# A change to a kernel

A Trainium2 kernel in Tile. Each change is traced through the code before it is run; then its result is given, and at the end why.

## The inputs

From the reference program:

~~~python
D_MODEL = 1024
BATCH = 1
SEQ = 128
DEPTH = 1
DEC_BATCH = 1
DEC_SEQ = 512
PAST_LEN = 128
GRID_W = 64
N_DIR = 2
D_LRU = 1024
LRU_HEADS = 16
LRU_BLOCK = D_LRU // LRU_HEADS
CONV_W = 4
LRU_C = 8.0
D_S5 = 512
S5_GROUP = 16
S5_GROUPS = D_S5 // S5_GROUP
S5_STATE = 64
D_FF = 2816
EPS = 1e-6
kernel_name = "hybrid_rglru_s5_diffusion_step"
~~~

## The kernel

This version passes the check below. Parts that the changes do not touch are left out, as marked.

~~~python
import math
from collections import deque
from contextlib import ExitStack
import concourse.bass as bass
import concourse.tile as tile
from concourse import mybir
from concourse.masks import make_identity
from concourse._compat import with_exitstack
F32 = mybir.dt.float32
F32R = mybir.dt.float32r
AF = mybir.ActivationFunctionType
ALU = mybir.AluOpType
PSUM = bass.MemoryType.PSUM
DRAM = bass.MemoryType.DRAM
D = 1024
KD = D // 128
NP = 128
NS = 512
T = NP + NS
HT = T // 2
TW = 648
TS = T + 2
GRID_W = 64
NCH = 81
# ... lines 25 to 33 left out
def hybrid_step_kernel(ctx: ExitStack, tc: tile.TileContext, A, y_prompt, y_sample, o_lru, o_re, o_im):
    nc = tc.nc
    PE, ACT, DVE, POOL, SP = nc.tensor, nc.scalar, nc.vector, nc.gpsimd, nc.sync
    ctx.enter_context(tc.manual_schedule())
    cp = ctx.enter_context(tc.tile_pool(name="const", bufs=1, side="left"))
    wp = ctx.enter_context(tc.tile_pool(name="weights", bufs=3, side="left"))
    hp = ctx.enter_context(tc.tile_pool(name="hn", bufs=2, side="left"))
    tp = ctx.enter_context(tc.tile_pool(name="tok", bufs=20, side="left"))
    psm = tc.tile_pool(name="ps", bufs=4, space=PSUM)
    ps = psm.__enter__()
    dp = ctx.enter_context(tc.tile_pool(name="dram", bufs=1, space=DRAM))
    def tt(out, a, b, op, eng=None):
        (eng or DVE).tensor_tensor(out=out, in0=a, in1=b, op=op)
    def act(out, in_, func, **kw):
        ACT.activation(out=out, in_=in_, func=func, **kw)
    def mm(out, lhsT, rhs, start, stop):
        PE.matmul(out, lhsT=lhsT, rhs=rhs, start=start, stop=stop, skip_group_check=True)
    def psq(name):
        return ps.tile([128, 1024], F32, tag="q", name=name)
    def ttile(name, shape=(128, TW), dt=F32, pool=None):
        return (pool or tp).tile(list(shape), dt, tag="t", name=name)
    bg = deque()
    credit = [0.0]
    def bg_run(us=1e9, upto=None):
        credit[0] = us if upto or us > 1e8 else credit[0] + us
        while bg and credit[0] > 0:
            if upto and upto not in [job for _, job in bg]:
                break
            cost, job = bg.popleft()
            if callable(job):
                job()
            credit[0] -= cost
        if upto or not bg:
            credit[0] = 0.0
    def bg_mark(name):
        bg.append((0.0, name))
    def dump(name, ap):
        if name in DBG:
            SP.dma_start(out=DBG[name], in_=ap)
# ... lines 73 to 76 left out
    def transpose(out, in_):
        k = in_.shape[0]
        PE.transpose(out, in_, ident[0:k, 0:k])
    def warm(func):
        act(cp.tile([128, 2], F32, tag="shift", bufs=2, name="warm")[:, 0:1], halfpi, func)
    def keep_busy(n, src=None):
        q = psq("busy")
        src = ident if src is None else src
        for _ in range(n):
            transpose(q[0:src.shape[-1], 0:128], src)
    units = []
    state = {"fetched": 0, "split": 0, "cap": 2}
    def unit(src, shape, split=True):
        units.append({"src": src, "shape": list(shape), "split": split})
        return len(units) - 1
    def fetch_to(n):
        while state["fetched"] < min(n, state["cap"]):
            u = units[state["fetched"]]
            pool, tag, bufs = u.get("rawpool", (wp, "raw", 4))
            u["raw"] = pool.tile(u["shape"], F32, tag=tag, bufs=bufs, name="raw")
            SP.dma_start(out=u["raw"], in_=u["src"])
            state["fetched"] += 1
    def split_next(eng=None, lo_eng=None, late=None):
        while state["split"] < len(units):
            i = state["split"]
            u = units[i]
            state["split"] += 1
            if not u["split"]:
                continue
            fetch_to(i + 1)
            pool, bufs = u.get("pool", (wp, 3))
            u["hi"] = pool.tile(u["shape"], F32R, tag="wh", bufs=bufs, name="wh")
            u["lo"] = pool.tile(u["shape"], F32R, tag="wl", bufs=bufs, name="wl")
            if eng is None:
                act(u["hi"], u["raw"], AF.Copy)
            else:
                eng.tensor_copy(out=u["hi"], in_=u["raw"])
            if late is None:
                tt(u["lo"], u["raw"], u["hi"], ALU.subtract, lo_eng)
            else:
                late.append(lambda: tt(u["lo"], u["raw"], u["hi"], ALU.subtract))
            fetch_to(i + 5)
            return True
        return False
    def use(i, ahead=2, eng=None):
        while True:
# ... lines 123 to 127 left out
            split_next(eng)
        return units[i]["hi"], units[i]["lo"]
    def split_act(hi, lo, src, hi_eng="act", lo_eng=None):
        if hi_eng == "act":
            act(hi, src, AF.Copy)
        else:
            hi_eng.tensor_copy(out=hi, in_=src)
        tt(lo, src, hi, ALU.subtract, lo_eng)
    def mtile(q, w, x, ks, first=True, last=True, halves=(0, 1), ht=HT):
        n = len(ks)
        for a, k in enumerate(ks):
            wh, wl = w[a]
            xh, xl = x[k]
            for b, (ww, xx) in enumerate(((wh, xh), (wh, xl), (wl, xh))):
# ... lines 142 to 148 left out
    def colmajor(w, c0, n=128):
        return w[:, c0:c0 + n].rearrange("(k p) c -> p k c", p=128)
    w_in, w_gate, w_mod = A["w_in"][0], A["w_gate"][0], A["w_mod"][0]
    w_plru, w_ps5, w_out = A["w_proj_lru"][0], A["w_proj_s5"][0], A["w_out"][0]
    w_ffi, w_ffo, w_glu = A["w_ff_in"][0], A["w_ff_out"][0], A["s5_w_glu"][0]
    U_XS = [unit(colmajor(w_in, 2048 + m * 128), (128, KD, 128)) for m in range(4)]
    U_G, U_MOD = [], {1: [], 2: []}
    def mod_units(g, k):
        for a in range(2):
            c0 = g * 2048 + a * 1024
            U_MOD[g].append(unit(w_mod[k * 128:(k + 1) * 128, c0:c0 + 1024], (128, 1024), split=False))
    GO = [m for m in range(16) if m != 7] + [7]
    for m in range(15):
        U_G.append(unit(colmajor(w_gate, GO[m] * 128), (128, KD, 128)))
        if 6 <= m < 14:
            mod_units(1, m - 6)
    U_XA, U_GA = [], []
    U_GLU = None
    for c in range(0, 8, 2):
        for j in range(2):
            U_XA.append(unit(colmajor(w_in, (c + j) * 128), (128, KD, 128)))
        for j in range(2):
            U_GA.append(unit(colmajor(w_in, 1024 + (c + j) * 128), (128, KD, 128)))
# ... lines 172 to 182 stand in the diff
            mod_units(2, m - 2)
        if m < 8:
            U_PL.append(unit(colmajor(w_plru, m * 128), (128, KD, 128)))
        else:
            U_WO.append(unit(w_out[(m - 8) * 128:(m - 7) * 128, :], (128, 1024)))
    U_FI = []
    for m in range(KFF):
        U_FI.append([unit(colmajor(w_ffi, c), (128, KD, 128), split=m < 2) for c in (m * 128, DFF + m * 128)])
    U_FO = [[unit(w_ffo[b * 256:(b + 1) * 256, h * 512:(h + 1) * 512].rearrange("(k p) c -> p k c", p=128),
                  (128, 2, 512)) for b in range(KFF // 2)] for h in range(2)]
    s5p = tc.tile_pool(name="s5", bufs=1, side="right")
    s5 = s5p.__enter__()
    stp = tc.tile_pool(name="start", bufs=1, side="right")
    st = stp.__enter__()
    crow = ttile("crow")[0:16, 0:128]
    SP.dma_start(out=crow[0:8], in_=A["c_ctx"].rearrange("(k p) -> k p", p=128))
    SP.dma_start(out=crow[8:16], in_=A["c"][0].rearrange("(k p) -> k p", p=128))
    lr = st.tile([64, N5], F32, name="lr")
    li = st.tile([64, N5], F32, name="li")
    ldt = st.tile([64, 1], F32, name="ldt")
    ACT.dma_start(out=ldt, in_=A["s5_log_dt"][0].rearrange("d (g o) -> (d g) o", o=1))
    ACT.dma_start(out=lr, in_=A["s5_a_re"][0].rearrange("d g p -> (d g) p"))
    ACT.dma_start(out=li, in_=A["s5_a_im"][0].rearrange("d g p -> (d g) p"))
    def htile(name, dt, n):
        return hp.tile([128, KD * TS], dt, tag="H", name=name)[:, 0:n]
    xall = htile("xall", F32, 5 * D).rearrange("p (i c) -> p i c", i=5)
    ball = htile("ball", F32, 5 * D)
# ... lines 210 to 217 stand in the diff
    POOL.dma_start(out=brow[48:56], in_=A["g_pre_mix"][0].rearrange("(k p) -> k p", p=128))
    VOFF = {}
    off = 0
    DVE.memset(vrow, 0.0)
    for name, n in (("g_pre_ffn", 8), ("conv_w", 32), ("conv_b", 8), ("s5_d", 4),
                    ("s5_b_glu", 4), ("b_gate", 16), ("lru_b_r", 16), ("lru_b_i", 16), ("lru_lambda", 16)):
        src = A[name][0]
        if len(src.shape) == 2:
            src = src.rearrange("a (k p) -> (a k) p", p=128)
        else:
            src = src.rearrange("(k p) -> k p", p=128)
        POOL.dma_start(out=vrow[off:off + n], in_=src)
        VOFF[name] = off
        off += n
    POOL.dma_start(out=srow, in_=A["state_lru"][0, 0].rearrange("d (k p) -> (d k) p", p=128))
    POOL.dma_start(out=h0row[0:32], in_=A["state_s5_re"][0, 0].rearrange("d (g a) p -> (d g) (a p)", a=2))
    POOL.dma_start(out=h0row[32:64], in_=A["state_s5_im"][0, 0].rearrange("d (g a) p -> (d g) (a p)", a=2))
    wm = {}
    def wm_load(a, k, tag):
        t = wp.tile([128, 1024], F32, tag=tag, bufs=4 if tag == "raw" else 3, name="wm")
        SP.dma_start(out=t, in_=w_mod[k * 128:(k + 1) * 128, a * 1024:(a + 1) * 1024])
        wm[a, k] = t
    for k, tag in enumerate(("raw", "raw", "wh", "wl", "wh", "wl", "wh", "wl")):
# ... lines 241 to 245 left out
    act(ct_, crow, AF.Tanh, scale=0.5)
    DVE.scalar_tensor_tensor(out=ct_, in0=ct_, scalar=1.0, in1=crow, op0=ALU.add, op1=ALU.mult)
    q = psq("q_c")
    transpose(q[:, 0:16], ct_)
    DVE.tensor_scalar(out=cst[:, :, 0:2], in0=q[:, 0:16].rearrange("p (s k) -> p k s", s=2), scalar1=0.5,
                      scalar2=None, op0=ALU.mult)
    dt = st.tile([64, 1], F32, name="dt")
    act(dt, ldt, AF.Exp)
    rr = st.tile([64, 12, N5], F32, name="rr")
    (R_LRD, R_LID, R_N, R_RED, R_SIN, R_COS, R_MAG, R_ARE, R_AIM, R_DEN, R_T, R_U) = range(12)
    def R(i):
        return rr[:, i, :]
    DVE.tensor_scalar(out=R(R_LRD), in0=lr, scalar1=dt, scalar2=None, op0=ALU.mult)
    act(R(R_MAG), R(R_LRD), AF.Exp)
# ... lines 260 to 275 stand in the diff
                      op0=ALU.mult, op1=ALU.add)
    DVE.tensor_scalar(out=R(R_N), in0=R(R_N), scalar1=-MAGIC, scalar2=None, op0=ALU.add)
    prev = R(R_LID)
    for cw in (6.28125, 1.9350051879882812e-3, 3.0199159819567e-7):
        DVE.scalar_tensor_tensor(out=R(R_RED), in0=R(R_N), scalar=-cw, in1=prev, op0=ALU.mult, op1=ALU.add)
        prev = R(R_RED)
    PIF = 3.1415925
    DVE.tensor_scalar(out=R(R_RED), in0=R(R_RED), scalar1=PIF, scalar2=-PIF, op0=ALU.min, op1=ALU.max)
    ss = st.tile([128, 16], F32, name="ss")
    q = psq("junk")
    for i0, i1 in ((0, 2), (2, 4), (4, 5)):
# ... lines 287 to 292 stand in the diff
        for i in range(i0, i1):
            DVE.tensor_scalar(out=xall[:, i], in0=xall[:, i], scalar1=ss[:, 8 + i:9 + i], scalar2=None, op0=ALU.mult)
    act(R(R_SIN), R(R_RED), AF.Sin)
    act(R(R_T), R(R_RED), AF.Abs)
    act(R(R_COS), R(R_T), AF.Sin, scale=-1.0, bias=halfpi[0:64])
    dup = st.tile([64, 4, 2, N5], F32, name="dup")
    def rows_factor():
        tt(R(R_DEN), lr, lr, ALU.mult)
        tt(R(R_U), li, li, ALU.mult)
        tt(R(R_DEN), R(R_DEN), R(R_U), ALU.add)
        DVE.reciprocal(out=R(R_DEN), in_=R(R_DEN))
        tt(R(R_ARE), R(R_MAG), R(R_COS), ALU.mult)
        tt(R(R_AIM), R(R_MAG), R(R_SIN), ALU.mult)
        DVE.tensor_scalar(out=R(R_N), in0=R(R_ARE), scalar1=-1.0, scalar2=None, op0=ALU.add)
        tt(R(R_T), R(R_N), lr, ALU.mult)
        tt(R(R_U), R(R_AIM), li, ALU.mult)
        tt(R(R_T), R(R_T), R(R_U), ALU.add)
        tt(R(R_MAG), R(R_T), R(R_DEN), ALU.mult)
        tt(R(R_T), R(R_AIM), lr, ALU.mult)
        tt(R(R_U), R(R_N), li, ALU.mult)
        tt(R(R_T), R(R_T), R(R_U), ALU.subtract)
        tt(R(R_COS), R(R_T), R(R_DEN), ALU.mult)
        for i, src in enumerate((R_ARE, R_AIM, R_MAG, R_COS)):
            DVE.tensor_copy(out=dup[:, i], in_=R(src).unsqueeze(1).to_broadcast([64, 2, N5]))
# ... lines 317 to 326 left out
        DVE.tensor_scalar(out=dst[:, 0, :], in0=src, scalar1=-1.0, scalar2=None, op0=ALU.mult)
        DVE.tensor_copy(out=dst[:, 1, :], in_=src)
# ... lines 329 to 335 left out
        DVE.tensor_scalar(out=FIS[0:64], in0=FST[0:64, 1, 0:64], scalar1=-1.0, scalar2=None, op0=ALU.mult)
        DVE.tensor_copy(out=FIS[64:128], in_=FST[64:128, 1, 0:64])
# ... lines 338 to 343 left out
    def bn_make(d):
        t = ttile(f"bn{d}")[:, 0:512].rearrange("p (r g h) -> p r g h", r=2, h=H5)
        v = [B2[i][d].rearrange("p (g a) h -> p g a h", a=2) for i in range(2)]
        DVE.tensor_copy(out=t[0:64, 0], in_=v[0][0:64, :, 0, :])
        DVE.tensor_copy(out=t[64:128, 0], in_=v[1][64:128, :, 1, :])
        DVE.tensor_copy(out=t[0:64, 1], in_=v[1][0:64, :, 0, :])
        DVE.tensor_copy(out=t[64:128, 1], in_=v[0][64:128, :, 1, :])
        bn.append(t)
# ... lines 352 to 363 left out
    def bb_make(d):
# ... lines 365 to 367 left out
        tt(o, B2[0][d], FST[:, 0, s].unsqueeze(2).to_broadcast([128, 32, H5]), ALU.mult)
        tt(t, B2[1][d], FIS[:, s].unsqueeze(2).to_broadcast([128, 32, H5]), ALU.mult)
        tt(o, o, t, ALU.add)
    def powers(lo_, n):
# ... lines 372 to 378 left out
        tt(r_o, t0, t1, ALU.subtract)
# ... lines 380 to 382 left out
    bg.append((2.5, tables))
    for d in range(2):
        bg.append((1.2, lambda d=d: bn_make(d)))
        bg.append((2.1, lambda d=d: cmul(d, gslot(d, 0), bn[d], FST[:, 0, 64:96], FX)))
        for k in range(1, 8):
            bg.append((2.1, lambda d=d, k=k: cmul(d, gslot(d, k), gslot(d, k - 1), PR[:, 1, 64:96], AX[:, 0])))
        bg_mark(f"G{d}")
    for lo_, n in ((1, 1), (2, 2), (4, 4)):
        bg.append((1.0 + 0.7 * n, lambda lo_=lo_, n=n: powers(lo_, n)))
    def step_factor():
        re, im = PR[:, 8, 64:96], PI[:, 8, 64:96]
        signed_pair(AX[:, 1], im)
        for o, v in ((MX[:, 0, 0], re), (MX[:, 0, 1], AX[:, 1, 0]), (MX[:, 1, 0], im), (MX[:, 1, 1], re)):
            DVE.tensor_copy(out=o, in_=v)
    bg.append((1.2, step_factor))
    V = cp.tile([128, 128], F32, name="V")
    h0 = cp.tile([128, 16], F32, name="h0")
    bmt = cp.tile([128, 56], F32, name="bmt")
    s0 = s5.tile([128, 2, 32], F32, name="s0")
    def vec(name, i):
        o = VOFF[name] + i
        return V[:, o:o + 1]
    modT = cp.tile([128, 3, 4, 4, 2], F32, name="modT")
    mod0 = cp.tile([128, 2, KD, 2], F32, name="mod0")
    def mod0_step(a, k, q):
# ... lines 408 to 416 stand in the diff
        tt(mod0[:, a].rearrange("p (j b) s -> p b j s", b=2),
           q2[:, 0:256].rearrange("p (b j s) -> p b j s", b=2, j=4)[:, :, :, 0:2],
           bmt[:, a * 8:a * 8 + 8].rearrange("p (j b) -> p b j", b=2).unsqueeze(3).to_broadcast([128, 2, 4, 2]),
           ALU.add)
    gsc = dp.tile([2, 2, 1024], F32, name="gsc")
    mq = {}
    def mod_step(g, k, w):
        if k == 0:
            mq[g] = psq("q_m")
        for j in range(4):
            mm(mq[g][32 * j:32 * j + 32, 0:512], cst[:, k, :],
               w[j // 2][:, (j % 2) * 512:(j % 2) * 512 + 512], k == 0, k == KD - 1)
    def mod_pre(g):
        bm, gx = ttile("bm")[:, 0:512], ttile("gx")[:, 0:512]
        DVE.memset(bm, 0.0)
        DVE.memset(gx, 0.0)
        j0, nm = ((0, "g_post_mix"), (2, "g_post_ffn"))[g - 1]
        for s in range(2):
            r = 32 * j0 + s
            o = g * 2048 + j0 * 512
            SP.dma_start(out=bm[r:r + 33:32], in_=A["b_mod"][0, o:o + 1024].rearrange("(j c) -> j c", j=2))
            SP.dma_start(out=gx[r:r + 33:32], in_=A[nm][0].rearrange("(j c) -> j c", j=2))
        return bm, gx
    def mod_done(g, pre=None):
        q = mq[g]
        row = ttile("mrow")[:, 0:512]
        act(row, q[:, 0:512], AF.Copy)
        q2 = psq("q_m2")
# ... lines 445 to 449 left out
        if g:
# ... lines 451 to 453 left out
            for j in range(2):
                r = 32 * ((g - 1) * 2 + j)
                SP.dma_start(out=gsc[g - 1, :, j * 512:(j + 1) * 512], in_=gx[r:r + 2])
    def mod_raw(g, k):
        fetch_to(U_MOD[g][2 * k + 1] + 1)
        return [units[U_MOD[g][2 * k + a]]["raw"] for a in range(2)]
    def vec_columns():
        q = psq("q_v")
        transpose(q[:, 0:128], vrow)
        transpose(q[:, 128:144], srow)
        transpose(q[:, 144:200], brow)
        transpose(q[:, 512:576], h0row)
        act(V, q[:, 0:128], AF.Copy)
        act(h0, q[:, 128:144], AF.Copy)
        act(bmt, q[:, 144:200], AF.Copy)
        act(s0, q[:, 512:576].rearrange("p (a b) -> p a b", a=2), AF.Copy)
    def rows_columns():
        q = psq("q_a")
# ... lines 472 to 506 stand in the diff
        gsh, hsh, gsc_, hsc, gn = 1, 1, 2, 0, "g_pre_ffn"
        for jj in range(2):
            DVE.tensor_copy(out=sh[:, i, 4 * jj:4 * jj + 4], in_=modT[:, gsh, :, hsh * 2 + jj, :])
            DVE.scalar_tensor_tensor(
                out=sc[:, i, 4 * jj:4 * jj + 4], in0=modT[:, gsc_, :, hsc * 2 + jj, :], scalar=1.0,
                in1=V[:, VOFF[gn] + 4 * jj:VOFF[gn] + 4 * jj + 4].unsqueeze(2).to_broadcast([128, 4, 2]),
                op0=ALU.add, op1=ALU.mult)
    DVE.scalar_tensor_tensor(
        out=sc[:, 0], in0=mod0[:, 1], scalar=1.0,
        in1=bmt[:, 48:56].unsqueeze(2).to_broadcast([128, KD, 2]),
        op0=ALU.add, op1=ALU.mult)
    late[0]()
    hnh = htile("hnh", F32R, KD * TS).rearrange("p (k t) -> p k t", k=KD)
    hnl = htile("hnl", F32R, KD * TS).rearrange("p (k t) -> p k t", k=KD)
    def hn_make(k):
        t = xnT[k]
        seg = ((0, NP), (NP, T))
        for s, (a, b) in enumerate(seg):
            act(hnh[:, k, a:b], t[:, a:b], AF.Copy, scale=sc[:, 0, k, s:s + 1])
        for s, (a, b) in enumerate(seg):
# ... lines 527 to 535 stand in the diff
    hn = [(hnh[:, k], hnl[:, k]) for k in range(KD)]
    sp = cp.tile([128, 2, 16], F32, name="sp")
    lam = V[:, VOFF["lru_lambda"]:VOFF["lru_lambda"] + 16]
    elam = sp[:, 0]
    def softplus_exp():
        act(elam, lam, AF.Abs)
        act(elam, elam, AF.Exp, scale=-1.0)
    def softplus():
        w16 = ttile("w16")[:, 0:96].rearrange("p (a b) -> p a b", a=6)
        DVE.tensor_scalar(out=w16[:, 1], in0=elam, scalar1=2.0, scalar2=None, op0=ALU.add)
        DVE.reciprocal(out=w16[:, 1], in_=w16[:, 1])
        tt(w16[:, 1], w16[:, 1], elam, ALU.mult)
        tt(w16[:, 2], w16[:, 1], w16[:, 1], ALU.mult)
        DVE.memset(w16[:, 3], 1.0 / 17)
        for n in (15, 13, 11, 9, 7, 5, 3, 1):
# ... lines 551 to 553 left out
        DVE.tensor_scalar(out=w16[:, 4], in0=lam, scalar1=-1.0, scalar2=0.0, op0=ALU.mult, op1=ALU.max)
        DVE.scalar_tensor_tensor(out=w16[:, 5], in0=w16[:, 3], scalar=2.0, in1=w16[:, 4],
                                 op0=ALU.mult, op1=ALU.add)
        DVE.tensor_scalar(out=sp[:, 0], in0=w16[:, 5], scalar1=4.0, scalar2=None, op0=ALU.mult)
        DVE.tensor_scalar(out=sp[:, 1], in0=w16[:, 5], scalar1=-8.0, scalar2=None, op0=ALU.mult)
# ... lines 559 to 561 left out
    def c_tables():
        for i, dst in enumerate((P0, Q0)):
            q = psq("q_cc")
# ... lines 565 to 567 left out
            if i == 0:
                act(dv[0:64], q[0:64], AF.Copy)
                act(dv[64:128], q[64:128], AF.Copy, scale=-1.0)
            else:
                act(dv, q, AF.Copy)
# ... lines 573 to 576 left out
    def shift(q, bias=None, eng=None):
# ... lines 578 to 580 left out
        elif bias is None:
            act(b, q[:, 832:834], AF.Copy)
        else:
            act(b, q[:, 832:834], AF.Identity, bias=bias)
        return b
    def seg_act(out, q, func, b):
        for s, (lo_, hi_) in enumerate(((0, NP), (NP, T))):
            act(out[:, lo_:hi_], q[:, 192 + lo_:192 + hi_], func, bias=b[:, s:s + 1])
    def xs_out(m, q):
        xu = ttile("xu")
        v = xu.rearrange("p (j c) -> p j c", c=NCH)
        DVE.memset(v[:, :, 16:17], 0.0)
        b = shift(q)
        act(v[:, :, 0:16], q[:, 192:320].rearrange("p (c j) -> p j c", j=8), AF.Identity, bias=b[:, 0:1])
        DVE.tensor_scalar(out=v[:, :, 17:81], in0=q[:, 320:832].rearrange("p (j c) -> p j c", j=8),
                          scalar1=b[:, 1:2], scalar2=None, op0=ALU.add)
        SP.dma_start(out=Ud[8 * m:8 * m + 8].rearrange("g h j c -> (g h) (j c)"), in_=xu)
    def u_load(m):
# ... lines 599 to 616 stand in the diff
        SP.dma_start(out=cr[:, :, i, :], in_=A[nm][0].rearrange("d (o g) h p -> (g h) (d o) p", g=8))
# ... lines 618 to 623 stand in the diff
    for m in range(2):
# ... lines 625 to 642 stand in the diff
    stp.__exit__(None, None, None)
    fp = tc.tile_pool(name="scan", bufs=1, side="right")
    fpool = fp.__enter__()
    F = fpool.tile([128, 2, 32, 82], F32, name="F")
    gd = dp.tile([16, 128, T], F32, name="gd")
    def gate_job(m, pool=None):
        q = psq("q_g")
        mtile(q, wblocks(U_G[m]), hn, range(KD))
        g = ttile("gate", pool=pool)
        seg_act(g, q, AF.Sigmoid, shift(q, vec("b_gate", GO[m])))
        if pool is None:
            ACT.dma_start(out=gd[GO[m]], in_=g[:, 0:T])
        return g[:, 0:T]
    def state_stage(d):
        bmt = {}
        def prep(p):
            q = psq("q_bt")
# ... lines 660 to 664 left out
            act(b[:, 0:512], q[:, 0:512], AF.Copy)
# ... lines 666 to 669 left out
        for lo_, n in ((0, 6), (6, 6), (12, 4)):
            q = psq("q_s")
# ... lines 672 to 680 left out
            bg_run(2.6 if n == 6 else 1.6)
            src = q.rearrange("p (r c) -> p r c", r=2)[:, :, 0:n * NCH].rearrange("p r (g c) -> p r g c", c=NCH)
            dst = F[:, :, 16 * d + lo_:16 * d + lo_ + n]
            if d == 0:
                DVE.tensor_copy(out=dst[:, 0, :, 1:82], in_=src[:, 0])
                act(dst[:, 1, :, 1:82], src[:, 1], AF.Copy)
            else:
                for r in range(2):
                    for a, b, o in ((0, 16, 1), (17, 81, 18)):
# ... lines 690 to 692 left out
                        else:
                            act(dv, sv, AF.Copy)
# ... lines 695 to 697 left out
        DVE.tensor_copy(out=F[:, :, :, 17], in_=s0)
# ... lines 699 to 721 left out
    def p_step(d, k, ab):
# ... lines 723 to 726 left out
        tt(Pt[d][:, :, k - 1 if d else 8 - k, :], a, b, ALU.subtract)
# ... lines 728 to 730 left out
    def k_setup():
        POOL.memset(dcol, 0.0)
        for j in range(4):
            POOL.dma_start(out=dcol[32 * j:32 * j + 16],
                           in_=A["s5_d"][0].rearrange("(q j h o) -> j h q o", q=8, j=4, o=1)[j])
# ... lines 736 to 739 left out
    def k_stage(qi):
        q = psq("q_k")
# ... lines 742 to 751 left out
        kt = ttile("kt")[:, 0:240]
        act(kt, q[:, 0:240], AF.Copy)
        ACT.dma_start(out=Kd[4 * qi:4 * qi + 4].rearrange("g p x -> (g p) x"), in_=kt)
    def y_load(ct, half):
        tk = ttile("tk")
        g0 = 8 * ct + 4 * half
        for g in range(4):
            b = Kd[g0 + g, 0:16, 0:8 * H5]
            SP.dma_start(out=tk[:, g * 128:(g + 1) * 128],
                         in_=bass.AP(tensor=b.tensor, offset=b.offset, ap=[[H5, 8]] + list(b.ap)))
        return tk
    k_setup()
    Pt, pab = [], []
    def p_start(d):
# ... lines 766 to 772 stand in the diff
    sg0, sg1 = state_stage(0), state_stage(1)
    bg_run(upto="G0")
    next(sg0)
    bg_run(1.0)
    next(sg0)
    p_start(0)
    for k in range(1, 9):
        bg.append((2.1, lambda k=k: p_step(0, k, pab)))
    for d in range(2):
        bg.append((2.1, lambda d=d: bb_make(d)))
    for m in range(1, 3):
        gate_job(m)
        bg_run(GB)
    bg_run(upto="G1")
    next(sg1)
    gate_job(3)
    bg_run(GB)
# ... lines 790 to 793 left out
    for k in range(1, 9):
        bg.append((2.1, lambda k=k: p_step(1, k, pab)))
    bg_mark("P")
    for c in range(64):
        bg.append((1.6 if c < 16 else 0.9, lambda c=c: scan_step(c)))
    for m in range(4, 14):
        gate_job(m)
        bg_run(GB + (1.6 if m < 12 else 0))
        if m < 12:
            mod_step(1, m - 4, mod_raw(1, m - 4))
        if m >= 10:
            bg_run(upto="P")
            for qi in range(2):
                k_stage(2 * (m - 10) + qi)
            bg_run(3.0)
# ... lines 809 to 811 left out
    bg_run()
    vs, vsh = [], []
    def y_states(ct):
        Hst = []
        for d in range(2):
# ... lines 817 to 819 left out
            for ri in range(2):
                for a in range(2):
                    for (o, n, p0) in (((0, 81, 0),) if d == 0 else ((0, 16, 0), (17, 64, 17))):
# ... lines 823 to 826 left out
                        if (ri + a) % 2:
                            act(dv, sv, AF.Copy)
# ... lines 829 to 832 left out
            Hst.append(h)
        return Hst
    def y_mm(ct, tks, Hst):
        ysb = [ttile(f"ysb{a}") for a in range(2)]
        for half in range(2):
            tk = tks[half]
            g0 = 8 * ct + 4 * half
            q = psq("q_y")
# ... lines 841 to 847 left out
            for a in range(2):
                src = q[0:NCH, 0:512].rearrange("p (g j h) -> p j g h", g=4, j=8)[:, ::-1][:, 4 * a:4 * a + 4]
                dst = ysb[a][0:NCH, 0:512].rearrange("p (j g h) -> p j g h", j=4, g=8)[:, :, 4 * half:4 * half + 4]
                if a:
                    act(dst, src, AF.Copy)
# ... lines 853 to 855 left out
    def y_out(ct, ysb):
        q = psq("q_yt")
# ... lines 858 to 861 left out
        qv = q.rearrange("p (a x) -> p a x", a=2)[:, :, 0:4 * NCH].rearrange("p a (j c) -> p a j c", c=NCH)
        act(v[:, 0:NP].rearrange("p (c a j) -> p a j c", a=2, j=4), qv[:, :, :, 0:16], AF.Gelu_apprx_tanh)
        act(v[:, NP:T].rearrange("p (a j c) -> p a j c", a=2, j=4), qv[:, :, :, 17:81], AF.Gelu_apprx_tanh)
        vs.append(v)
    lows = []
    def low():
        while lows:
            lows.pop(0)()
    lw = []
    def lw_fetch(c):
        for i, nm in enumerate(("lru_w_r", "lru_w_i")):
            for a in range(2):
                SP.dma_start(
                    out=lw[c % 2][64 * a:64 * a + 64].rearrange("p (d i) c -> p d i c", i=2)
                    [:, :, i, 64 * a:64 * a + 64],
                    in_=A[nm][0, :, 2 * c + a].rearrange("d p c -> p d c"))
# ... lines 878 to 880 left out
    def lru_xa(c):
        q = psq("q_xa")
        mtile(q, wblocks(U_XA[c]), hn, range(KD))
        return q
    lps = [tp]
# ... lines 886 to 896 left out
        DVE.tensor_scalar(out=u, in0=x[:, 0:644], scalar1=vec("conv_w", c), scalar2=vec("conv_b", c),
                          op0=ALU.mult, op1=ALU.add)
# ... lines 899 to 902 left out
    def lru_ul(c):
# ... lines 904 to 906 left out
        act(uh, u, AF.Copy)
        tt(ul, u, uh, ALU.subtract)
        fr[c] += (uh, ul)
    def lru_w(c):
        wh = ttile("lwh", dt=F32R, pool=lp)[:, 0:512].rearrange("p (a c) -> p a c", a=4)
        wl = ttile("lwl", dt=F32R, pool=lp)[:, 0:512].rearrange("p (a c) -> p a c", a=4)
        act(wh, lw[c % 2], AF.Copy)
        tt(wl, lw[c % 2], wh, ALU.subtract)
# ... lines 915 to 917 left out
    def lru_ga(c, ahead=2):
        q = psq("q_ga")
        mtile(q, wblocks(U_GA[c], ahead=ahead), hn, range(KD))
        return q
    def lru_gelu(c, q):
        g = ttile("gel")[:, 0:T]
# ... lines 924 to 926 left out
    def lru_gates(c):
        u, uh, ul, wh, wl = fr[c]
        r = {}
        for d, i in DI:
            q = psq("q_gl")
            a = 2 * d + i
            for b, (ww, xx) in enumerate(((wh, uh), (wl, uh), (wh, ul))):
# ... lines 934 to 936 left out
            t = ttile("ri", pool=lp)[:, 0:644]
# ... lines 938 to 944 left out
    def lru_decay(cs, between=None, then=None):
        ta = {}
        for c in cs:
            for d in range(2):
                ta[c, d] = ttile("ta", pool=lp)[:, 0:644]
                act(ta[c, d], bk[c][d, 0], AF.Tanh, scale=sp[:, 0, d * 8 + c:d * 8 + c + 1])
        if between:
            between()
        for c in cs:
            for d in range(2):
                act(bk[c][d, 0], bk[c][d, 0], AF.Exp, scale=sp[:, 1, d * 8 + c:d * 8 + c + 1])
        if then:
            then()
        for c in cs:
            for d in range(2):
                t = ta[c, d]
                act(t, t, AF.Sqrt)
        return ta
    def lru_drive(ta, cs):
        for c in cs:
            for d in range(2):
                t = ta[c, d]
                DVE.scalar_tensor_tensor(out=t, in0=bk[c][d, 0], scalar=1.0, in1=t, op0=ALU.add, op1=ALU.mult)
                tt(bk[c][d, 1], bk[c][d, 1], t, ALU.mult)
    def lru_scan(c):
        r = bk.pop(c)
        h = [ttile("hh", pool=lp) for d in range(2)]
        for d in range(2):
            for p0, n, o in SEG:
                ini = h0[:, d * 8 + c:d * 8 + c + 1] if o else 0.0
                ov, av, bv = h[d][:, o:o + n], r[d, 0][:, p0:p0 + n], r[d, 1][:, p0:p0 + n]
                if d:
                    ov, av, bv = ov[:, ::-1], av[:, ::-1], bv[:, ::-1]
                DVE.tensor_tensor_scan(out=ov, data0=av, data1=bv, initial=ini, op0=ALU.mult, op1=ALU.add)
        DVE.tensor_copy(out=nl[:, 0, c:c + 1], in_=h[0][:, NP - 1:NP])
        DVE.tensor_copy(out=nl[:, 1, c:c + 1], in_=h[1][:, 0:1])
        hf, hb = h[0][:, 0:T], h[1][:, 0:T]
        tt(hf, hf, hb, ALU.add)
        bk[c] = hf
    def lru_finish(c):
        hf = bk.pop(c)
        tt(hf, hf, gel.pop(c), ALU.mult)
        yh = ttile(f"yah{c}", dt=F32R, pool=lp)[:, 0:T]
        yl = ttile(f"yal{c}", dt=F32R, pool=lp)[:, 0:T]
        act(yh, hf, AF.Copy)
        ya.append((yh, yl))
        lows.append(lambda: tt(yl, hf, yh, ALU.subtract))
        dump(f"ya{c}", hf)
    fin = ttile("fin")
    DVE.tensor_copy(out=fin[:, 0:64].rearrange("p (a b) -> p a b", a=2), in_=F[:, :, :, 16])
    hst = y_states(0)
    gate_job(14)
    q = psq("q_ns")
    transpose(q[0:64, 0:128], fin[:, 0:64])
    fo = ttile("fin")
    DVE.tensor_copy(out=fo[0:64, 0:128], in_=q[0:64, 0:128])
    SP.dma_start(out=o_re[0, 0].rearrange("d (g a) p -> (d g) (a p)", a=2), in_=fo[0:32, 0:128])
    SP.dma_start(out=o_im[0, 0].rearrange("d (g a) p -> (d g) (a p)", a=2), in_=fo[32:64, 0:128])
    xs0 = []
    for ct in range(4):
# ... lines 1005 to 1008 left out
        xq = lru_xa(ct) if ct < 2 else lru_ga(ct - 2)
        y_out(ct, ysb)
        if ct < 2:
            xs0.append(lru_x(ct, xq))
        else:
            lru_gelu(ct - 2, xq)
    fp.__exit__(None, None, None)
    s5p.__exit__(None, None, None)
    lpool = tc.tile_pool(name="lru", bufs=27, side="right")
    lp = lpool.__enter__()
    lps.append(lp)
    for i in range(2):
        lw.append(lp.tile([128, 4, 128], F32, tag=f"lw{i}", bufs=1, name=f"lw{i}"))
        DVE.memset(lw[i], 0.0)
        lw_fetch(i)
    for ct in range(4):
        v = vs[ct]
        vh = ttile(f"vsh{ct}", dt=F32R, pool=lp)[:, 0:T]
        vl = ttile(f"vsl{ct}", dt=F32R, pool=lp)[:, 0:T]
        act(vh, v[:, 0:T], AF.Copy)
        tt(vl, v[:, 0:T], vh, ALU.subtract)
        vsh.append((vh, vl))
    yf, ys = [], []
    def glu_job(m):
        q = psq("q_glu")
        mtile(q, wblocks(U_GLU[m // 2], 4, (m % 2) * 128), vsh, range(4))
        g = ttile("sg")[:, 0:T]
        act(g, q[:, 192:832], AF.Sigmoid, bias=vec("s5_b_glu", m))
        tt(g, g, vs[m][:, 0:T], ALU.mult)
        yf.append(g)
        dump(f"ys{m}", g)
    for m in range(4):
        glu_job(m)
        if m % 2:
            lru_conv(m // 2, xs0[m // 2])
            lru_ul(m // 2)
    softplus()
    for c in range(2):
        lru_w(c)
    ta = None
    for c in range(2, 8, 2):
        q = lru_xa(c)
        if ta:
# ... lines 1052 to 1064 stand in the diff
        lru_conv(c, xs[0])
        xs.append(lru_x(c + 1, q))
        lru_gates(c - 2)
        lru_gates(c - 1)
        lru_conv(c + 1, xs[1])
        gq = [lru_ga(c)]
        def middle():
            lru_iu(c - 2)
            lru_iu(c - 1)
            for j in range(2):
                lru_ul(c + j)
            for j in range(2):
# ... lines 1077 to 1083 stand in the diff
        if c < 6:
            for j in range(2):
                lru_gelu(c + j, gq[j])
        warm(AF.Sigmoid)
    gate_t = {}
    def gate_load(m, pool):
        g = ttile("gld", pool=pool)[:, 0:T]
        ACT.dma_start(out=g, in_=gd[m])
        gate_t[m] = g
    mp = []
    def ps5_job(m):
        q = psq("q_p5")
        mtile(q, wblocks(U_PS[m // 2], 4, (m % 2) * 128), ys, range(4))
        t = gate_t.pop(8 + m)
        tt(t, q[:, 192:832], t, ALU.mult)
        mp.append(t)
# ... lines 1100 to 1136 stand in the diff
    ps5(5)
    ps5(6)
    ps5(7)
    mt = []
    def mix_split(m):
        if m == 7:
            tt(mp[m], t, mp[m], ALU.add, POOL)
            dump(f"m{m}", mp[m])
        mh = ttile(f"mh{m}", dt=F32R)[:, 0:T]
        ml = ttile(f"ml{m}", dt=F32R)[:, 0:T]
        act(mh, mp[m], AF.Copy)
        tt(ml, mp[m], mh, ALU.subtract)
        mt.append((mh, ml))
    for m in range(8):
        mod_step(2, m, mod_raw(2, m))
        q = psq("q_pl")
# ... lines 1153 to 1155 left out
        if m < 3:
            gate_load(4 + m, lp)
        g = gate_t.pop(m)
        t = g if m < 7 else ttile("t7")[:, 0:T]
# ... lines 1160 to 1163 left out
        if m == 1:
            q = psq("q_nl")
            transpose(q[0:16, 0:128], nl.rearrange("p d k -> p (d k)"))
            nlo = ttile("nlo", pool=lp)
            DVE.tensor_copy(out=nlo[0:16, 0:128], in_=q[0:16, 0:128])
            SP.dma_start(out=o_lru[0, 0].rearrange("d (k p) -> (d k) p", p=128), in_=nlo[0:16, 0:128])
# ... lines 1170 to 1181 left out
    hn2h = htile("hn2h", F32R, KD * T).rearrange("p (k t) -> p k t", k=KD)
    hn2l = htile("hn2l", F32R, KD * T).rearrange("p (k t) -> p k t", k=KD)
    st2 = cp.tile([128, 5, 4], F32, name="st2")
    xr = {}
    def x_load(i):
        t = wo.tile([128, D], F32, tag="xr", bufs=2, name="xr")
        src = A["x_prompt"][0] if i == 0 else A["x_sample"][0, (i - 1) * 128:i * 128, :]
        SP.dma_start(out=t, in_=src)
        xr[i] = t
    def rstd(o, eng_sum):
        DVE.tensor_scalar(out=o, in0=eng_sum, scalar1=1.0 / D, scalar2=EPS, op0=ALU.mult, op1=ALU.add)
        DVE.reciprocal(out=o, in_=o)
        act(o, o, AF.Sqrt)
    xn2 = {}
    def wo_mm(i, mid):
        q = psq("q_wo")
        tok = slice(128 * i, 128 * i + 128)
        for k in range(KD):
# ... lines 1200 to 1205 left out
            for b, (xx, ww) in enumerate(((mh, wh), (ml, wh), (mh, wl))):
# ... lines 1207 to 1210 left out
    def wo_evac(i, q):
# ... lines 1212 to 1215 left out
        DVE.scalar_tensor_tensor(out=x1, in0=q, scalar=st2[:, i, 1:2], in1=G1[s], op0=ALU.mult, op1=ALU.mult)
        tt(x1, x1, xr.pop(i), ALU.add)
        SP.dma_start(out=x1d[i], in_=x1)
# ... lines 1219 to 1222 left out
        DVE.tensor_scalar(out=w, in0=x1, scalar1=st2[:, i, 3:4], scalar2=None, op0=ALU.mult)
        xn2[i] = w
    def hn2_tile(i):
# ... lines 1226 to 1228 left out
        q = psq("q_x2")
# ... lines 1230 to 1235 left out
        for a in range(2):
            ks = slice(4 * a, 4 * a + 4)
            act(hn2h[:, ks, tok], w3[:, ks], AF.Copy)
            tt(hn2l[:, ks, tok], w3[:, ks], hn2h[:, ks, tok], ALU.subtract)
    for i in range(5):
        mid = {7: lambda: hn2_tile(i - 1)} if i else {3: lambda: mix_split(7)}
        if i == 4:
            mid[3] = lambda: [split_next(lo_eng=(DVE, POOL, POOL)[j]) for j in range(3)]
# ... lines 1244 to 1248 left out
        if i == 0:
            for s in range(2):
                SP.dma_start(out=G1[s], in_=gsc[0, s:s + 1, :].to_broadcast([128, D]))
# ... lines 1252 to 1263 left out
    def ff_mm(j, halves=(0, 1)):
        m, i = divmod(j, 2)
        if j not in ffq:
            ffq[j] = psq("q_ff")
# ... lines 1268 to 1273 left out
    def ff_act(m):
        s = ttile("sl")[:, 0:T]
# ... lines 1276 to 1278 left out
        acts.append(s)
# ... lines 1280 to 1289 left out
    lo_t, hi_t = slice(0, HT), slice(HT, T)
# ... lines 1291 to 1295 left out
    def sums(m):
# ... lines 1297 to 1300 left out
        tt(s12[:, 1], s12[:, 0], ra[:, 0:KH], ALU.subtract, POOL)
        tt(s34[:, 0], ra[:, 0:KH], rb[:, 0:KH], ALU.subtract, POOL)
        tt(s34[:, 1], ra[:, KH:KD], s12[:, 1], ALU.subtract, POOL)
        return ra, s12, s34, rb[:, KH:KD]
    def wsplit(src, small=False):
# ... lines 1306 to 1308 left out
        act(hi, src, AF.Copy)
        tt(lo, src, hi, ALU.subtract)
        return [(hi[:, k:k + KH], lo[:, k:k + KH]) for k in range(0, KH if small else KD, KH)]
    def prod(o, w, x, first=True):
        for k in range(KH):
            for b, (ww, xx) in enumerate(((w[0], x[0]), (w[0], x[1]), (w[1], x[0]))):
                mm(o[:, 0:HT], ww[:, k], xx[:, k], first and k == 0 and b == 0, k == KH - 1 and b == 2)
    for k in range(KD):
        tt(f[k][:, 512:T], hn2h[:, k, 512:T], hn2l[:, k, 512:T], ALU.add)
    sm = sums(2)
    tk = [[ttile("tk")[:, 0:T].rearrange("p (j t) -> p j t", j=2) for j in range(2)] for k in range(KH)]
    for k in range(KH):
        a, b = tk[k]
        p, q = f[k], f[k + KH]
        tt(a[:, 0], p[:, hi_t], p[:, lo_t], ALU.subtract)
        tt(a[:, 1], q[:, hi_t], a[:, 0], ALU.subtract)
        tt(b[:, 0], q[:, hi_t], p[:, hi_t], ALU.subtract, POOL)
    for k in range(KH):
        tt(tk[k][1][:, 1], f[k + KH][:, lo_t], tk[k][0][:, 1], ALU.subtract, POOL)
    ff_mm(0, (1,))
    split_next()
    for k in range(KH):
        act(Th[:, 0:2, k], tk[k][0], AF.Copy)
        tt(Tl[:, 0:2, k], tk[k][0], Th[:, 0:2, k], ALU.subtract)
# ... lines 1333 to 1335 left out
    def t3_split():
        for k in range(KH):
            act(Th[:, 2, k], tk[k][1][:, 0], AF.Copy)
            tt(Tl[:, 2, k], tk[k][1][:, 0], Th[:, 2, k], ALU.subtract)
    def t4_split():
        for k in range(KH):
            act(hn2h[:, k, hi_t], tk[k][1][:, 1], AF.Copy)
            tt(hn2l[:, k, hi_t], tk[k][1][:, 1], hn2h[:, k, hi_t], ALU.subtract)
# ... lines 1344 to 1358 left out
    def act_split(m, pool):
        s = acts[m]
        hi, lo = [ttile(f"a{n}{m}", (128, TW if pool is tp else T), F32R, pool)[:, 0:T] for n in "hl"]
        act(hi, s, AF.Copy)
        tt(lo, s, hi, ALU.subtract)
        acts[m] = (hi, lo)
    for m in range(2, KFF):
# ... lines 1366 to 1368 left out
        s = (ttile(f"act{m}") if m < NTP else ttile(f"act{m}", (128, T), pool=fpool))[:, 0:T]
        prod(X, x1[0], B11)
        act(m1, X[:, 0:HT], AF.Copy)
# ... lines 1372 to 1376 left out
        act(m5, Y[:, 0:HT], AF.Copy)
        prod(X, x2[1], T2, False)
        act(u2, X[:, 0:HT], AF.Copy)
# ... lines 1380 to 1383 left out
        else:
            split_next()
        prod(X, x3[0], T3, False)
        act(u3, X[:, 0:HT], AF.Copy)
        if more:
            y2 = wsplit(sm[1])
        else:
            split_next()
# ... lines 1392 to 1397 left out
        else:
            split_next()
# ... lines 1400 to 1411 left out
        acts.append(s)
# ... lines 1413 to 1417 left out
    def ff_block(h, blk, i, acc, w):
        wh, wl = w
        tok = slice(128 * i, 128 * i + 128)
        for kk in range(2):
            k = 2 * blk + kk
            ah, al = acts[k]
            for b, (xx, ww) in enumerate(((ah, wh), (al, wh), (ah, wl))):
# ... lines 1425 to 1427 left out
    for blk in range(NB):
        w = use(U_FO[0][blk])
        for m in range(2 * blk, min(2 * blk + 4, KFF)):
            if not isinstance(acts[m], tuple):
                act_split(m, opool if m < NAH + 10 else tp if m < 20 else fpool)
        for i in range(5):
            ff_block(0, blk, i, acc0[i], w)
        if blk == 2:
# ... lines 1436 to 1439 left out
            for s in range(2):
                SP.dma_start(out=G2[s], in_=gsc[1, s:s + 1, :].to_broadcast([128, D]))
            for i in range(5):
                SP.dma_start(out=x1b[:, i], in_=x1d[i])
# ... lines 1444 to 1460 left out
    for i in (0, 4, 2, 1, 3):
        for j, blk in enumerate(range(NB - LAST, NB)):
# ... lines 1463 to 1471 left out
        DVE.scalar_tensor_tensor(out=t, in0=acc1[i], scalar=r, in1=G2[s][:, 512:1024], op0=ALU.mult, op1=ALU.mult)
        dst = y_prompt[0] if i == 0 else y_sample[0, (i - 1) * 128:i * 128, :]
        if i == 3:
            DVE.scalar_tensor_tensor(out=o0, in0=f0[i], scalar=r, in1=o0, op0=ALU.mult, op1=ALU.add)
            SP.dma_start(out=dst[:, 0:512], in_=o0)
            tt(o1, t, o1, ALU.add)
            ACT.dma_start(out=dst[:, 512:1024], in_=o1)
        else:
            DVE.scalar_tensor_tensor(out=o0, in0=f0[i], scalar=r, in1=o0, op0=ALU.mult, op1=ALU.add)
            tt(o1, t, o1, ALU.add, POOL)
            SP.dma_start(out=dst, in_=x1b[:, i])
# ... lines 1483 to 1485 left out
_INS = ['x_prompt', 'x_sample', 'c', 'state_lru', 'state_s5_re', 'state_s5_im', 'c_ctx', 'w_mod', 'b_mod',
        'g_pre_mix', 'g_post_mix', 'g_pre_ffn', 'g_post_ffn', 'w_in', 'conv_w', 'conv_b', 'lru_w_r', 'lru_b_r',
        'lru_w_i', 'lru_b_i', 'lru_lambda', 's5_a_re', 's5_a_im', 's5_log_dt', 's5_b_re', 's5_b_im', 's5_c_re',
        's5_c_im', 's5_d', 's5_w_glu', 's5_b_glu', 'w_proj_lru', 'w_proj_s5', 'w_gate', 'b_gate', 'w_out',
        'w_ff_in', 'w_ff_out']
_OUTS = [(1, 128, 1024), (1, 512, 1024), (1, 1, 2, 1024), (1, 1, 2, 32, 64), (1, 1, 2, 32, 64)]
def kernel(**inputs):
# ... lines 1493 to 1501 left out
    outs = [nc.dram_tensor(f"out_{i}", list(s), F32, kind="ExternalOutput").ap() for i, s in enumerate(_OUTS)]
# ... lines 1503 to 1506 left out
~~~

## The check

Each version is built for the chip and then run in the instruction-level simulator with its race detector on. The run must end, and the outputs must be finite and agree with the reference within bounds. A version can fail by a data race, a semaphore race, a deadlock, NaN or inf, wrong values, a read of memory that it has not written, or a refusal by the build. The simulator fills memory that was never written with NaN and refuses most reads of bytes that still belong to an earlier tile. Tile gives a tile its slot at its first write; tiles of one tag take their slots in the order in which the code first writes them, while other ready work may be reordered; a deadlock over slots is found when the kernel is built. The race detector takes semaphore waits and drains, with what follows from them, as order. Queue order serves between TensorE's matmuls and transposes, except in the row-tile case below; on another engine it does not order a compute instruction's write after an earlier compute instruction's read, whatever the distance. It also counts as data races, when nothing orders them, two engines on one PSUM bank and 32-partition quadrant, reads included; two matmuls from different row tiles of one tiling mode into one bank and quadrant; and two Pool instructions in which different Q7 cores both read or both write the same 16 partitions, the cores being counted from each operand's start partition. A wait on an engine's compute instruction covers its earlier compute instructions. Most reads of SBUF or PSUM bytes last written under another tensor's name are refused, padding included.

## Change 1, to the kernel above

~~~diff
--- before.py
+++ after.py
@@ -172,11 +172,9 @@
             if c + j == 1:
                 U_GLU = [unit(w_glu[:, m * 256:m * 256 + 256].rearrange("(k p) c -> p k c", p=128), (128, 4, 256))
                          for m in range(2)]
+    U_G.append(unit(colmajor(w_gate, GO[15] * 128), (128, KD, 128)))
     U_PS = [unit(w_ps5[:, m * 256:m * 256 + 256].rearrange("(k p) c -> p k c", p=128), (128, 4, 256))
-            for m in range(2)]
-    U_G.append(unit(colmajor(w_gate, GO[15] * 128), (128, KD, 128)))
-    U_PS += [unit(w_ps5[:, m * 256:m * 256 + 256].rearrange("(k p) c -> p k c", p=128), (128, 4, 256))
-             for m in range(2, 4)]
+            for m in range(4)]
     U_PL, U_WO = [], []
     for m in range(16):
         if 2 <= m < 10:
@@ -210,8 +208,9 @@
     br = ball[0:64, 0:3072].rearrange("p (a b) -> p a b", a=3)
     for i in range(5):
         SP.dma_start(out=xall[:, i], in_=A["x_prompt"][0] if i == 0 else A["x_sample"][0, (i - 1) * 128:i * 128, :])
-    for i, nm in enumerate(("s5_b_re", "s5_b_im", "s5_b_re")):
-        SP.dma_start(out=br[:, i, :], in_=A[nm][0].rearrange("d g p h -> (d g) (p h)"))
+    def b_load():
+        for i, nm in enumerate(("s5_b_re", "s5_b_im", "s5_b_re")):
+            ACT.dma_start(out=br[:, i, :], in_=A[nm][0].rearrange("d g p h -> (d g) (p h)"))
     rows = ttile("rows")
     vrow, h0row, srow, brow = rows[:, 0:128], rows[0:64, 128:256], rows[0:16, 256:384], rows[0:56, 384:512]
     POOL.dma_start(out=brow[0:48], in_=A["b_mod"][0].rearrange("(k p) -> k p", p=128))
@@ -260,16 +259,13 @@
     warm(AF.Sqrt)
     brv = br.rearrange("r c (p h) -> r h c p", h=H5)
     B2 = [[ttile(f"B2{i}{d}")[:, 0:512].rearrange("p (g h) -> p g h", h=H5) for d in range(2)] for i in range(2)]
+    late_b = []
     def b_layout(i):
         q = psq("q_b")
         for h in range(H5):
             transpose(q[:, h * 64:(h + 1) * 64], brv[:, h, i:i + 2, :])
         qv = q.rearrange("p (h d g) -> p d g h", d=2, g=32)
-        for d in range(2):
-            if i:
-                act(B2[i][d], qv[:, d], AF.Copy)
-            else:
-                DVE.tensor_copy(out=B2[i][d], in_=qv[:, d])
+        late_b.append(lambda d: act(B2[i][d], qv[:, d], AF.Copy) if i else DVE.tensor_copy(out=B2[i][d], in_=qv[:, d]))
     DVE.tensor_scalar(out=R(R_LID), in0=li, scalar1=dt, scalar2=None, op0=ALU.mult)
     MAGIC = 12582912.0
     DVE.tensor_scalar(out=R(R_N), in0=R(R_LID), scalar1=1.0 / (2 * math.pi), scalar2=MAGIC,
@@ -287,6 +283,8 @@
         o, r = ss[:, i0:i1], ss[:, 8 + i0:8 + i1]
         for i in range(i0, i1):
             act(q, xall[:, i], AF.Square, accum_out=ss[:, i:i + 1])
+        if i0 == 0:
+            b_load()
         DVE.tensor_scalar(out=r, in0=o, scalar1=1.0 / D, scalar2=EPS, op0=ALU.mult, op1=ALU.add)
         DVE.reciprocal(out=r, in_=r)
         act(r, r, AF.Sqrt)
@@ -408,9 +406,11 @@
         for j in range(4):
             mm(q[32 * j:32 * j + 32, 0:256], cst[:, k, :], wm[a, k][:, j * 256:(j + 1) * 256],
                k == 0, k == KD - 1)
-    def mod0_done(a, q):
+    def mod0_done(a, q, fill=None):
         row = ttile("mrow")[:, 0:256]
         act(row, q[:, 0:256], AF.Copy)
+        if fill:
+            fill()
         q2 = q[:, 512:1024]
         for b in range(2):
             transpose(q2[:, b * 128:(b + 1) * 128], row[:, b * 128:(b + 1) * 128])
@@ -472,35 +472,32 @@
         for i in range(4):
             transpose(q[:, i * 64:(i + 1) * 64], dup[:, i].rearrange("r a p -> r (a p)"))
         DVE.tensor_copy(out=qas.rearrange("p a b -> p (a b)"), in_=q[:, 0:256])
-    keep_busy(22, ss[:, 1:2])
+    keep_busy(28, ss[:, 1:2])
     xnT = []
     qm = psq("q_m")
-    for k in range(KD):
-        q = psq("q_x")
-        for i in range(5):
-            transpose(q[:, i * 128:(i + 1) * 128], xall[:, i, k * 128:(k + 1) * 128])
-        t = ttile(f"xnT{k}")
-        if k in (0, 3):
-            DVE.tensor_copy(out=t[:, 0:T], in_=q[:, 0:T])
-        else:
-            act(t[:, 0:T], q[:, 0:T], AF.Copy)
-        xnT.append(t)
-        if k in (1, 3):
-            b_layout(k // 2)
-        if k == 1:
-            rows_factor()
-        mod0_step(1, k, qm)
+    rows_factor()
+    for k in range(KD + 1):
+        if k < KD:
+            q = psq("q_x")
+            for i in range(5):
+                transpose(q[:, i * 128:(i + 1) * 128], xall[:, i, k * 128:(k + 1) * 128])
+            t = ttile(f"xnT{k}")
+            if k in (4, 6):
+                DVE.tensor_copy(out=t[:, 0:T], in_=q[:, 0:T])
+            else:
+                act(t[:, 0:T], q[:, 0:T], AF.Copy)
+            xnT.append(t)
+        if k:
+            mod0_step(1, k - 1, qm)
+        if k == 3:
+            rows_columns()
         if k == 4:
-            rows_columns()
-            bg_run(3.7)
-        if k == 5:
-            bg_run(1.8)
             vec_columns()
-        if k == 6:
-            bg_run(1.8)
+            bg_run(2.5)
     late = []
+    mod0_done(1, qm, lambda: b_layout(0))
     split_next(late=late)
-    mod0_done(1, qm)
+    b_layout(1)
     sc = cp.tile([128, 2, KD, 2], F32, name="sc")
     sh = cp.tile([128, 2, KD, 2], F32, name="sh")
     def mod_vecs(i):
@@ -527,9 +524,13 @@
             DVE.scalar_tensor_tensor(out=hnl[:, k, a:b], in0=t[:, a:b], scalar=sc[:, 0, k, s:s + 1],
                                      in1=hnh[:, k, a:b], op0=ALU.mult, op1=ALU.subtract)
     hn_make(0)
+    late_b[0](0)
+    late_b[0](1)
     split_next()
     for k in range(1, KD):
         hn_make(k)
+        if k in (1, 2):
+            late_b[1](k - 1)
     for k, tag in enumerate(("raw", "raw", "wh", "wl", "raw", "raw", "raw", "raw")):
         wm_load(0, k, tag)
     state["cap"] = len(units)
@@ -599,18 +600,15 @@
         for j in range(8):
             SP.dma_start(out=U[m][16 * j:16 * j + 16].rearrange("h (g c) -> h g c", c=NCH),
                          in_=Ud[8 * m:8 * m + 8, :, j, :].rearrange("g h c -> h g c"))
-    keep_busy(8)
-    bg_run(4.0)
-    xq = [psq(f"q_xs{m}") for m in range(3)]
+    xq = [psq(f"q_xs{m}") for m in range(2)]
     qm = psq("q_m")
-    mod0_step(0, 0, qm)
     for k in range(KD):
         for m in range(2):
             w = [(units[U_XS[m]]["hi"][:, k], units[U_XS[m]]["lo"][:, k])]
             mtile(xq[m], w, hn, [k], first=k == 0, last=k == KD - 1, halves=(0,))
-            if m == 0 and k < KD - 1:
-                mod0_step(0, k + 1, qm)
-        if k == 4:
+        mod0_step(0, k, qm)
+        if k == 5:
+            bg_run(3.3)
             w2 = wblocks(U_XS[2], ahead=0)
     mod0_done(0, qm)
     for i, nm in enumerate(("s5_c_re", "s5_c_im", "s5_c_re")):
@@ -618,6 +616,7 @@
     shv = mod0[:, 0]
     DVE.tensor_copy(out=hnh[:, :, T:TS], in_=shv)
     tt(hnl[:, :, T:TS], shv, hnh[:, :, T:TS], ALU.subtract)
+    xq.append(psq("q_xs2"))
     mtile(xq[2], w2, hn, range(KD), halves=(0,))
     softplus_exp()
     bg_run(4)
@@ -625,18 +624,18 @@
         mtile(xq[m], wblocks(U_XS[m], ahead=0), hn, range(KD), halves=(1,))
         if m == 0:
             split_next()
-        bg_run(1.4 + 1.2 * m)
+        bg_run(2.4 + 1.0 * m)
         if m:
             u_load(m - 1)
         xs_out(m, xq[m])
     mtile(xq[2], w2, hn, range(KD), halves=(1,))
     w = wblocks(U_XS[3])
-    bg_run(1.5)
+    bg_run(2.4)
     u_load(1)
     xs_out(2, xq[2])
     q = psq("q_xs")
     mtile(q, w, hn, range(KD))
-    bg_run(5)
+    bg_run(6.6)
     u_load(2)
     xs_out(3, q)
     c_tables()
@@ -766,7 +765,7 @@
         Pt.append(s5.tile([128, 32, 8, H5], F32, tag=f"gp{d}", name=f"Pt{d}"))
         if d == 0:
             pab.extend(ttile(f"pab{i}") for i in range(2))
-    GB = 5.7
+    GB = 6.2
     gate_job(0)
     u_load(3)
     bg_run(GB)
@@ -1052,13 +1051,6 @@
             lru_drive(ta, (c - 4, c - 3))
             lru_scan(c - 4)
         xs = [lru_x(c, q)]
-        if c == 6:
-            for m, g in enumerate(yf):
-                yh = ttile(f"ysh{m}", dt=F32R)[:, 0:T]
-                yl = ttile(f"ysl{m}", dt=F32R)[:, 0:T]
-                act(yh, g, AF.Copy)
-                tt(yl, g, yh, ALU.subtract)
-                ys.append((yh, yl))
         q = lru_xa(c + 1)
         if ta:
             lru_scan(c - 3)
@@ -1077,7 +1069,7 @@
                 lru_w(c + j)
             gq.append(lru_ga(c + 1, ahead=1))
         ta = lru_decay((c - 2, c - 1), middle, split_next)
-        if c > 2:
+        if c == 4:
             lru_finish(c - 4)
             lru_finish(c - 3)
             low()
@@ -1100,37 +1092,39 @@
     ps5 = ps5_job
     lru_gates(6)
     lru_gates(7)
+    gate_t[7] = gate_job(15, lp)
     lru_drive(ta, (4, 5))
     lru_iu(6)
     lru_iu(7)
+    for m, g in enumerate(yf):
+        yh = ttile(f"ysh{m}", dt=F32R)[:, 0:T]
+        yl = ttile(f"ysl{m}", dt=F32R)[:, 0:T]
+        act(yh, g, AF.Copy)
+        tt(yl, g, yh, ALU.subtract)
+        ys.append((yh, yl))
+    ta = lru_decay((6, 7), split_next, lambda: [lru_finish(2), lru_finish(3), low()])
     lru_scan(4)
     lru_scan(5)
     for j in range(2):
         lru_gelu(6 + j, gq[j])
-    split_next()
-    for m in range(8, 15):
+    for m in range(8, 16):
         gate_load(m, tp)
-    ta = lru_decay((6, 7), split_next, split_next)
+    ps5(0)
     for m in range(2):
         gate_load(m, lp)
-    ps5(0)
+    lru_drive(ta, (6,))
+    lru_scan(6)
+    ps5(1)
     lru_finish(4)
-    ps5(1)
+    ps5(2)
+    lru_drive(ta, (7,))
+    lru_scan(7)
     lru_finish(5)
     low()
-    lru_drive(ta, (6,))
-    split_next()
-    ps5(2)
-    lru_scan(6)
-    lru_drive(ta, (7,))
-    gate_load(15, tp)
+    ps5(3)
     for m in range(2, 4):
         gate_load(m, lp)
-    ps5(3)
     lru_finish(6)
-    lru_scan(7)
-    low()
-    gate_t[7] = gate_job(15, lp)
     ps5(4)
     lru_finish(7)
     low()
~~~

### Trace

1. Hunks in order.
 - Units: `U_G[15]` now precedes all four `U_PS` units.
 - `b_load` moves the `br` loads from SP to the ACT queue.
 - `b_layout` leaves its two evacuations in `late_b`.
 - `b_load()` is called when `i0 == 0`.
 - `mod0_done` gains `fill`.
 - The transpose loop runs `KD + 1` trips, with `mod0_step` one trip behind.
 - `late_b` calls go among the `hn_make` calls.
 - The `xq` loop has two tiles first and `q_xs2` later; `keep_busy(8)` goes.
 - Background credits and `GB` change.
 - The `ysh`/`ysl` split moves behind `lru_iu(7)`; `lru_finish(2)` and `lru_finish(3)` go into the last `lru_decay`.
 - `gate_job(15, lp)` moves before `lru_drive(ta, (4, 5))`; loads and `ps5` calls are reordered.

2. `b_load`. Is `br` written before `brv` is read? The three ACT DMAs fill `br[:, 0..2, :]` on 64 partitions in the first trip of the `ss` loop. The reads are the transposes in `b_layout`, first reached in `mod0_done(1, ...)`. Tile tracks that dependency. `i` and `nm` are local to the function, and the call happens once. Tag H is first written by `xall`, then `ball`, then `hnh`, `hnl`. `b_layout(1)` stands before `hn_make(0)`, so every reader of `ball` is issued before the `H` slots are wanted again.

3. `late_b`. Does the lambda capture a changing `i`? `i` and `qv` are locals of each `b_layout` call, so entry 0 keeps 0 and entry 1 keeps 1. Calls are `late_b[0](0)`, `late_b[0](1)` on DVE, then `late_b[1](0)`, `late_b[1](1)` on ACT at k = 1 and 2. All four `B2` tiles are written.

4. Who reads `B2` first? `bn_make(0)` follows `tables` in `bg`. `bg_run(2.5)` at k = 4 pops `tables` (2.5) and leaves 0.0, so the loop stops. The next printed call is `bg_run(3.3)` at k = 5 of the `xq` loop, after all `late_b` calls; it runs `bn_make(0)` (1.2) and the first `cmul` (2.1). The order holds.

5. PSUM slots: four of 4 KiB, two banks each. In `mod0_done(1)` `qm` is live and `q_b` takes a second; `b_layout(1)` takes a third. No printed request comes before the evacuations. In the `xq` loop `xq[0]`, `xq[1]` and `qm` make three; `q_xs2` is the fourth, after `mod0_done(0, qm)`. Its half 0 starts with `mtile(xq[2], w2, ...)`, so nothing reads it unwritten.

6. Transpose loop. Trip 0 makes `xnT0`; trip 4 makes `xnT4` on DVE and runs `mod0_step(1, 3)`; trip 8 runs only `mod0_step(1, 7)`. All eight steps occur, with start at 0 and stop at 7. `rows_factor()` writes `dup` before `rows_columns()` at trip 3; `tables` follows at trip 4. `vec_columns` writes `bmt` before `mod0_done` reads it.

7. `mod0_step(0, k, qm)` at k = 5 has issued steps 0 to 5 before `w2 = wblocks(...)`. The old loop at k = 4 had issued 0 to 5 too. The `raw` slots face the same state.

8. Does the changed credit leave jobs behind `stp.__exit__`? Counted over the printed calls, old credit is 3.7+1.8+1.8+4+4+1.4+2.6+1.5+5 = 25.8; new is 2.5+3.3+4+2.4+3.4+2.4+6.6 = 24.6. Jobs start at 21.7, 23.8, 25.9; both totals reach the one at 23.8 and not the next. The same jobs precede the exit.

9. Unit order. `lru_ga(6)` with ahead 2 reaches `G15`, and `split_next` in the decay splits `PS0`. `gate_job(15)` splits `PS1` into a freed slot (the body of `use` is left out; its names suggest this). The next decay splits `PS2` after `G15` is used. `ps5(2)` then wants `PS3` after `PS0`'s last use in `ps5(1)`. Three `wh` and three `wl` slots serve.

10. `lru_finish(2)` and `(3)`: are `bk[2]`, `bk[3]` and `gel` ready? `lru_scan(2)` and `(3)` ran at c = 6; `gel[2]`, `gel[3]` came at c = 2. Condition `c == 4` still finishes 0 and 1. `ya` keeps the order 0 to 7. `ys` is complete before `ps5(0)`.

11. Slots of `tp`, 20. After the decay: `ys` 8, `gel` 4 and 5, then `gel` 6 and 7, makes 12; `gate_load(8..15, tp)` adds 8, so 20 among printed tiles. Should one more be live, the ACT load waits for `lru_finish(4)`.

12. Slots of `lp`, 27, at `gate_job(15, lp)`. Is there a cycle? Printed tiles: `ya` 4, `hf` 2, `r` of 4 and 5 8, `ta` 4, `r` of 6 and 7 8: 26; the gate makes 27. `u` of 6 and 7 would add two, but its pool is in left-out lines. If it were `lp`, ACT would wait in `lru_gates(7)` for `lru_drive`, while DVE stood first at the `PS1` low split, which needs an ACT copy queued behind. The printed count fits exactly; the extra two cannot be shown.

13. PSUM there: `gq` holds two slots, leaving two for `lru_gates` and `gate_job`; each is evacuated before the next request needs it. `gate_t[7]` is set before the `m == 7` pop.

14. Weighing: no printed line yields a race, a stale read or a wrong value. The riskiest new access is the gate tile written in `lp` before `lru_drive(ta, (4, 5))`; the later `lru_finish(2)` and `(3)`, which leave `ya` at 4 tiles and `hf` at 2, keep the printed count at 27. A slot deadlock there remains the main danger. The forecast is a pass, with moderate confidence.

Verdict before the run: it passes the check (chance of passing: 57 in 100).

### Result

The version deadlocked.

~~~text
DeadlockException: Deadlock detected!
Tile raw_4887 (needed by I-4888, InstDMACopy from kernel.py::97) is waiting for a slot of tag 'raw' (without tag= or offset=, a tile's tag is its name) of pool 'weights' (bufs=4); all of that tag's slots are held by raw_4430, raw_4565, raw_4650, raw_4745.
Tile q_p5_4882 (needed by I-4889, InstMatmult from kernel.py::50) is waiting for a slot of tag 'q' of pool 'ps' (bufs=4); all of that tag's slots are held by q_ga_4425, q_ga_4508, q_p5_4809, q_p5_4852.
Tile yah2_4752 (needed by I-4754, InstActivation from kernel.py::48) is waiting for a slot of tag 't' of pool 'lru' (bufs=27); all of that tag's slots are held by gate_4700, hh_4254, hh_4326, ri_4355, ri_4364, ri_4373, ri_4382, ri_4391, ri_4400, ri_4409, ri_4418, ri_4580, ri_4589, ri_4598, ri_4607, ri_4616, ri_4625, ri_4634, ri_4643, ta_4733, ta_4735, ta_4737, ta_4739, yah0_4170, yah1_4174, yal0_4171, yal1_4175.
If the tiles on a line above must be live at the same time, raise bufs= for their tag or give some of them another tag.
  line 1497, in kernel: with tile.TileContext(nc) as tc:
~~~

## Trying a fix

The third line of the message holds the root: `yah2_4752` finds all 27 slots of pool `lru` taken by 1 `gate`, 2 `hh` (`bk[2]`, `bk[3]`), 16 `ri`, 4 `ta` of the decay of 6 and 7, and 4 `ya`. The new line `ta = lru_decay((6, 7), ...)` stands before `lru_scan(4)` and asks for `yah2` as a 28th tile. The 8 `ri` of 4 and 5 are released only by the later scans, whose `hh` tiles also need slots. ACT stops there, so `gelu` leaves both `q_ga` held and later splits leave `raw` held, likely the other two lines. Moving only the finishes would leave `lru_scan(4)` wanting slots 28 and 29. This repair releases those `ri` before the four `ta`: both scans go before the decay.

~~~diff
--- before.py
+++ after.py
@@ -1103,7 +1103,7 @@
         tt(yl, g, yh, ALU.subtract)
         ys.append((yh, yl))
-    ta = lru_decay((6, 7), split_next, lambda: [lru_finish(2), lru_finish(3), low()])
     lru_scan(4)
     lru_scan(5)
+    ta = lru_decay((6, 7), split_next, lambda: [lru_finish(2), lru_finish(3), low()])
     for j in range(2):
         lru_gelu(6 + j, gq[j])
~~~

Before the scans 23 slots are held; `lru_scan(4)` peaks at 25 and `lru_scan(5)` at 22, leaving 17. The `ta` tiles make 21, the finishes at most 25, then 23; two gate loads make 25. The scans need nothing from ACT work behind the decay. The remaining risk is pool `tok`: 8 `ys`, 4 `gel` and 8 gate loads fill all 20 slots, and one left-out live tile could close a second cycle that this deadlock hid. A pass is more likely than not. Chance of passing: 72 in 100.

The patched version passed the check.

The run confirms that the order fits `bufs=27` and that `tok` had no second cycle; the patched version was not run on a chip. It cures the fault, but moves more than the count asks: the `hh` tiles of both scans now stand ahead of `ta` in the tag's order. "both scans go before the decay" is false as a need: by the count, `lru_scan(4)` alone before the decay frees enough (20 held, 24 with `ta`, at most 27 in the finishes). Each scan frees two `ri` between its `hh` writes, so "25", "22" and "28 and 29" should be 24, 21 and 28.

## Why change 1 failed

Tiles of one tag take slots in the order the code first writes them; this rule comes from the check's text. A holder whose release needs a tile later in that order cannot make room. Before the change, 2 and 3 were finished under `if c > 2`, and `lru_scan(4)` and `lru_scan(5)` ran before the last decay, so its tiles found slots already released.

On a chip. The build stops while the instructions are being ordered, so no program exists and nothing reaches a chip.

The trace in hindsight. Step 14 went wrong in its forecast of a pass and in looking for the deadlock at the gate tile. Its count of 27, with `ya` at 4 and `hf` at 2, holds there but not once `lru_finish(2)` and `(3)` run. Each finish writes `yah` and `yal` in `lp` before its `hf` can go. Step 10 asked whether their inputs were ready, not whether slots were.

Step 12 counted correctly to 27 at `gate_job(15, lp)` but stopped there. What came next was printed: four old `ta` out, four new in, then `yh = ttile(f"yah{c}", dt=F32R, pool=lp)[:, 0:T]`, with `lru_scan(4)` below it.

Step 12's other suspicion, `u` tiles stalling `lru_gates(7)`, did not occur: the failing build got past that point, and the patched version passes with those lines unchanged.

To carry over. When a change moves allocations ahead of the code that frees slots of the same tag, recount the live tiles at every later first write, not only at the first full point, and ask whether any holder is freed without a tile that comes later in the tag's order.
